# A change to a kernel

A Trainium2 kernel in raw Bass for eight cores. Each change is traced through the code before it is run; then its result is given, and at the end why.

## The inputs

From the reference program:

~~~python
D_MODEL = 1024
BATCH = 8
SEQ = 2048
DEPTH = 2
DEC_BATCH = 128
DEC_SEQ = 8
PAST_LEN = 16384
PAGE_SIZE = 128
MIX_WIDTH = D_MODEL
POOL_WIDTH = MIX_WIDTH // 2
CONV_WIDTH = MIX_WIDTH - POOL_WIDTH
POOL_WINDOWS = (2, 4, 8, 16)
N_POOL_GROUPS = len(POOL_WINDOWS)
POOL_GC = POOL_WIDTH // N_POOL_GROUPS
POOL_BUF = max(POOL_WINDOWS) - 1
CONV_K = 3
CONV_BUF = CONV_K - 1
N_CONV_HEADS = 8
D_FF = 4 * D_MODEL
PLE_DIM = 256
IN_COLS = POOL_WIDTH + 3 * CONV_WIDTH
EPS = 1e-6
kernel_name = "hybrid_pool_shortconv_decoder_step"
def setup_inputs(seed: int = 0) -> dict:
    key = jax.random.key(seed)
    ks = jax.random.split(key, 24)
    n = lambda k, s, sc=1.0: jax.random.normal(k, s, jnp.float32) * sc
    return {
        "x_prompt": n(ks[0], (BATCH, SEQ, D_MODEL)),
        "x_sample": n(ks[1], (DEC_BATCH, DEC_SEQ, D_MODEL)),
        "state_pool": n(ks[2], (DEPTH, DEC_BATCH, POOL_BUF, POOL_WIDTH)),
        "state_conv": n(ks[3], (DEPTH, DEC_BATCH, CONV_BUF, CONV_WIDTH)),
        "p_prompt": n(ks[4], (DEPTH, BATCH, SEQ, PLE_DIM)),
        "p_sample": n(ks[5], (DEPTH, DEC_BATCH, DEC_SEQ, PLE_DIM)),
        "norm_mix": 1.0 + n(ks[6], (DEPTH, D_MODEL), 0.05),
        "w_in": n(ks[7], (DEPTH, D_MODEL, IN_COLS), D_MODEL ** -0.5),
        "pool_w": n(ks[8], (DEPTH, N_POOL_GROUPS, POOL_GC, POOL_GC), POOL_GC ** -0.5),
        "pool_scale": 1.0 + n(ks[9], (DEPTH, POOL_WIDTH), 0.1),
        "conv_w": n(ks[10], (DEPTH, CONV_K, CONV_WIDTH), CONV_K ** -0.5),
        "conv_b": n(ks[11], (DEPTH, CONV_WIDTH), 0.02),
        "w_out": n(ks[12], (DEPTH, MIX_WIDTH, D_MODEL), MIX_WIDTH ** -0.5),
        "norm_mlp": 1.0 + n(ks[13], (DEPTH, D_MODEL), 0.05),
        "w_up": n(ks[14], (DEPTH, D_MODEL, D_FF), D_MODEL ** -0.5),
        "w_down": n(ks[15], (DEPTH, D_FF, D_MODEL), D_FF ** -0.5),
        "norm_ple": 1.0 + n(ks[16], (DEPTH, D_MODEL), 0.05),
        "w_ple_gate": n(ks[17], (DEPTH, D_MODEL, D_MODEL), D_MODEL ** -0.5),
        "w_ple_proj": n(ks[18], (DEPTH, PLE_DIM, D_MODEL), PLE_DIM ** -0.5),
        "norm_f": 1.0 + n(ks[19], (D_MODEL,), 0.05),
    }
~~~

## The kernel

This version passes the check below. Parts that the changes do not touch are left out, as marked.

~~~python
import numpy as np
from contextlib import ExitStack
import concourse.bass as bass
import concourse.mybir as mybir
from concourse.bass_utils import run_bass_kernel_spmd
F32 = mybir.dt.float32
BF16 = mybir.dt.bfloat16
AF = mybir.ActivationFunctionType
ALU = mybir.AluOpType
NCORES = 8
D = 1024
KT = 8
# ... lines 13 to 16 left out
DEPTH = 2
# ... lines 18 to 25 left out
TW = [512, 512, 512, 512, 128]
TOFF = [0, 512, 1024, 1536, 2048]
NTOK = SEQ + NS
NT = 5
SMP = 4
NSLOT = 9
# ... lines 32 to 38 left out
def by_tile():
    return [(c, t) for grp in ([0, SMP], [1], [2], [3]) for c in range(KT) for t in grp]
def by_column():
# ... lines 42 to 48 stand in the diff
COMPLETES = {2: (0, 0), 3: (0, 1), 4: (1, 0), 7: (1, 1)}
FIRST_PART = {2: 1, 7: 5, 3: 6}
WEIGHT_SUM_OF = {5: 1, 6: 2, 7: 3, 3: 4}
TOKEN_SUM_OF = {5: 1, 6: 2, 7: 3, 4: 4}
def mlp_groups(l):
    return [(kind, l, q, p, two) for p in range(2) for q in range(4) for kind in ("uprod", "prod") for two in TWOS]
def group_keys(group):
    kind, l, q, p, two = group
    products = [(kind, l, q, p, mp, i) for i in PRODUCTS for mp in two]
    sample = [({"uprod": "up", "prod": "down"}[kind], l, q, c, SMP) for c in range(2 * two[0], 2 * two[0] + 4)] if p == 0 else []
    return sample + products if group == mlp_groups(l)[0] else products + sample
def mlp_keys(l):
    return [key for group in mlp_groups(l) for key in group_keys(group)]
def group_of(key):
    kind, l, q, p, mp, i = key
    return kind, l, q, p, TWOS[mp // 2]
def neighbour(group, by):
# ... lines 66 to 71 stand in the diff
def gate_order(l):
    alone = lambda t: [(c, t) for c in range(KT)]
    woven = []
# ... lines 75 to 92 left out
def weight_blocks():
    out = []
    for l in range(DEPTH):
        for half in range(2):
            out += [("in", l, part * 2 + half) for part in (0, 2, 3, 1)]
        out += [("out", l, i) for i in range(4)]
        for n in range(8):
            out += [("up", l, n * 4 + i) for i in range(2)]
            out += [("sum", l, i) for i in range(2)] if n == 0 else []
            out += [("up", l, n * 4 + i) for i in range(2, 4)]
            out += [("down", l, n * 4 + i) for i in range(4)]
        out += [("ple", l, 0)] + [("gate", l, i) for i in range(4)]
    return out
BLOCKS = weight_blocks()
BLOCK_NO = {b: i for i, b in enumerate(BLOCKS)}
def block_of(key):
    kind, l = key[0], key[1]
# ... lines 110 to 112 left out
    if kind in ("up", "down"):
        return (kind, l, key[2] * 4 + key[3] // 2)
    if kind in ("uprod", "prod"):
        return ({"uprod": "up", "prod": "down"}[kind], l, key[3] * 16 + key[2] * 4 + key[4])
    if kind == "ple":
        return ("ple", l, 0)
    return (kind, l, key[2] // 2)
def gathers(nm):
    return nm[2] != SMP and nm[:2] != ("mix", 0) and nm != ("fin", DEPTH - 1, 3) and not (nm[0] == "ple" and nm[2] in (2, 3))
def reduced(nm):
    return nm[2] == SMP and nm[0] in ("mlp", "ple")
def bunched(nm):
    return nm in (("mix", 1, SMP), ("fin", DEPTH - 1, SMP))
class Plan:
    def __init__(self):
        self.now, self.later, self.n = 0.0, [], 0
        self.bank, self.prior, self.held = {}, {}, set()
# ... lines 130 to 132 left out
        self.at = None
        self.slot, self.loads, self.slot_user, self.free = {}, {}, [None] * NSLOT, [True] * NSLOT
        self.before_load = {}
        self.issued, self.limit = 4, 4
        self.sums, self.rooted, self.waiting = {}, {}, {}
        self.lay_out()
    def take_bank(self, key, hold=False):
# ... lines 140 to 148 left out
        if key[0] in ("in", "out", "up", "down", "gate", "ple"):
            self.slot_user[self.slot[block_of(key)]] = key
        return b
    def more(self, limit=None):
# ... lines 153 to 160 stand in the diff
                self.loads.setdefault(self.at, []).append(blk)
            self.issued += 1
    def done_with(self, *blks):
        for blk in blks:
            self.free[self.slot[blk]] = True
            self.more()
    def put(self, *step):
        self.steps.setdefault(self.at, []).append(step)
# ... lines 169 to 171 left out
    def advance(self, by):
        to = self.now + by
        while self.later:
            it = min(self.later, key=lambda z: z[:2])
            if it[0] > to:
                break
# ... lines 178 to 187 left out
    def unit(self, key, t, n=KT):
        self.at = key
        self.advance(n * (TW[t] / 2400.0 + 0.0025))
    def follow(self, nm, k, wait, lag, pace, gap=1.5, then=None, head=None, slow=0.0, late=0.3, behind=None):
# ... lines 192 to 260 left out
        self.at = "end"
        self.drain()
    def first_half(self):
# ... lines 264 to 267 left out
        def group(g, t, banks):
# ... lines 269 to 283 left out
        self.at = ("first", "lead", 1)
# ... lines 285 to 289 left out
        self.at = ("first", "end", 1)
# ... lines 291 to 297 left out
        group(1, 3, (4, 2, 6, 0))
        self.next_bank = 3
        self.at = ("in", 0, "b", 1, 3)
        self.done_with(*BLOCKS[0:4])
    def in_stage(self, l):
        if l == 0:
            self.first_half()
        for half in in_halves(l):
            for grp in in_groups(l):
                if half == 1 and grp == [2]:
                    self.folds(l)
                for g in (2 * half, 2 * half + 1):
# ... lines 310 to 316 left out
            self.done_with(*[block_of(("in", l, p, 2 * half, 0)) for p in PARTS])
    def folds(self, l):
        def one(i):
            for gp in range(2):
                self.take_bank(("fold", l, i, gp))
                self.put("fold", l, i, gp)
        for i in range(4):
            self.after(2.0 + 2.5 * i, lambda i=i: one(i))
    def out_stage(self, l):
        def sums():
            for n, (j, half) in enumerate([(j, half) for j in range(1, 5) for half in range(2)]):
                self.after(0.6 + 0.7 * n, lambda j=j, half=half: self.put("tokens", "uprod", l, 0, 0, j, half))
        for c, t in by_tile():
            key = ("out", l, c, t)
            self.take_bank(key)
# ... lines 332 to 344 stand in the diff
        self.oldest = True
        for k in range(KT):
            self.follow(("mlp", l, 2), k, 6.0 + 7.0 * k, 5.0, 5.0, gap=6.0, slow=3.0)
            self.follow(("mlp", l, 3), k, 64.0 + 7.0 * k, 5.0, 5.0, gap=6.0, slow=3.0)
        tokens = [(j, half) for j in range(1, 5) for half in range(2)]
        for key in keys:
            small = key[0] in ("up", "down")
            if small:
                self.take_bank(key)
                if key[:3] == ("down", l, 3):
                    self.follow(("ple", l, SMP), key[3], 2.0, 8.0, 5.0, gap=6.0, late=5.0)
            else:
                kind, _, q, p, mp, i = key
                chain = ({"uprod": "uchain", "prod": "chain"}[kind], l, q, p, mp, CHAIN[i])
                if i in (1, 5, 2):
                    self.open.add(self.take_bank(chain))
                self.slot_user[self.slot[block_of(key)]] = key
                if i in WEIGHT_SUM_OF:
# ... lines 363 to 370 stand in the diff
            if not small and i in (4, 3, 2):
                self.open.discard(self.bank[chain])
                self.closed[self.bank[chain]] = self.now
            if last[block_of(key)] == key:
                self.done_with(block_of(key))
            if key == ("down", l, 3, KT - 1, SMP):
                for k in range(KT):
                    self.follow(("ple", l, 0), k, 12.0 + 6.0 * k, 5.0, 5.0, gap=6.0, slow=3.0)
                    self.follow(("ple", l, 1), k, 66.0 + 6.0 * k, 5.0, 5.0, gap=6.0, slow=3.0)
# ... lines 380 to 387 stand in the diff
            joined = ("fin" if last else "mix", l if last else l + 1, 1) if t == SMP else None
            nm = ("fin", l, t) if last else ("mix", l + 1, t)
            self.take_bank(("gate", l, c, t))
            self.take_bank(("ple", l, c, t))
            if last:
                later = t == 3 and on_pool(c, t)
                pace = {SMP: 0.5, 1: 1.1, 2: 1.3, 3: 0.6}.get(t, 2.0)
                self.follow(nm, c, max(3.0, 10.7 - 0.86 * c) if t == 0 else 4.4 if later else 3.0, 3.5 if t == 3 else 4.5, pace, gap=1.0 if t == 3 else 1.5, then="store", head=joined)
            else:
                pace = 0.9 if t == SMP else 2.4 if t == 3 else 2.0
                self.follow(nm, c, max(3.0, 10.7 - 0.86 * c) if t == 0 else 3.0, 4.5, pace, gap=10.0 if t == 3 else 1.5, head=joined,
                            slow=3.0 if t == 3 else 0.0)
            self.unit(("gate", l, c, t), t, 10)
            if c % 2 and t == 3:
                self.done_with(("gate", l, c // 2))
                if c == KT - 1:
                    self.done_with(("ple", l, 0))
PLAN = Plan()
def norm_column(nm):
    return {"mix": V_NMIX + nm[1] * 8, "mlp": V_NMLP + nm[1] * 8, "ple": V_NPLE + nm[1] * 8, "fin": V_NF}[nm[0]]
class Signal:
    def __init__(self, nc, es, name, known, by=1):
        self.sem, self.name, self.by, self.n = es.enter_context(nc.semaphore(name)), name, by, 0
        self.known, self.seen = None if known is None else known[name], {}
    def up(self, key=None):
        self.n += self.by
        self.seen[key] = self.n
        return self.by
    def at(self, key):
        return 1 if self.known is None else self.known[key]
def program(known):
    nc = bass.Bass("TRN2", target_bir_lowering=False)
    dt_in = lambda name, shape: nc.dram_tensor(name, shape, F32, kind="ExternalInput").ap()
    dt_out = lambda name, shape: nc.dram_tensor(name, shape, F32, kind="ExternalOutput").ap()
# ... lines 422 to 434 left out
    y_p = dt_out("y_p", [4, 128, KT, 512])
    y_s = dt_out("y_s", [128, KT, NS])
    npp = dt_out("npp", [DEPTH, 128, 4, POOL_BUF])
# ... lines 438 to 443 stand in the diff
    with es:
        sb = lambda name, shape, dt: es.enter_context(nc.sbuf_tensor(name, shape, dt))
        h = [sb(f"h{t}", [128, KT, TW[t]], F32) for t in range(NT)]
        xn = [sb(f"xn{t}", [128, KT, TW[t]], BF16) for t in range(NT)]
        fm_all = sb("fm", [128, KT * NTOK], BF16)
        fm = [fm_all[:, KT * TOFF[t]:KT * (TOFF[t] + TW[t])].rearrange("p (k n) -> p k n", k=KT) for t in range(NT)]
        ring = sb("ring", [128, NSLOT, KT * 256], BF16)
# ... lines 451 to 475 left out
        TOKENS = {"uprod": {1: in_pE[:, 0:2048], 2: in_pE[:, 2048:4096], 4: in_arena[:, 0:2048]},
                  "prod": {1: spare[:, 0:2048], 2: spare[:, 2048:4096], 4: spare[:, 4096:6144]}}
        PART = [{1: af(1024, 512), 5: af(1536, 512), 6: spare[:, 6144:7168].bitcast(F32)},
# ... lines 479 to 484 left out
        first_sq += [fm[t][:, k, :] for t in (2, 3) for k in (2, 3)]
        made = []
        def signal(name, by=1):
            made.append(Signal(nc, es, name, known, by))
            return made[-1]
        full = signal("full")
        sq, root, cE, cCV, zf, part, relu, fsq, sig, fold, scaled = [signal(n) for n in ("sq", "root", "cE", "cCV", "zf", "part", "relu", "fsq", "sig", "fold", "scaled")]
        sqv, xnd, cvp, win, tap, hres, tsum, whole, fsv, wsv, prod, pws, summed = [signal(n) for n in ("sqv", "xnd", "cvp", "win", "tap", "hres", "tsum", "whole", "fsv", "wsv", "prod", "pws", "summed")]
        const, add, eh_in, eh_out, kE, kS, kCV, cvh, hpool, rooted, wsum = [signal(n) for n in ("const", "add", "eh_in", "eh_out", "kE", "kS", "kCV", "cvh", "hpool", "rooted", "wsum")]
# ... lines 494 to 499 stand in the diff
        vcol = lambda c: vec[:, c:c + 1]
        stored_before = {SMP: 0, 2: SMP, 3: 1}
        root_copy = {2: Z_T, 3: EH[:].rearrange("p a b -> p (a b)")[:, 0:512]}
        def wcol(blk, cc, k):
            o = (cc * KT + k) * 128 if blk[0] == "in" else k * 256 + cc * 128
# ... lines 505 to 514 stand in the diff
                blk = block_of((kind, l, q, p, mp, 1))
                s = slot_in[plan.slot[blk]]
                e.wait_ge(s.sem, s.at(blk))
# ... lines 518 to 533 stand in the diff
            if j == 3:
# ... lines 535 to 541 stand in the diff
            name, l, t = nm
            if name == "mlp":
                return hres, ("out", l, k, t)
            if name == "ple":
                return hres, ("down", l, 3, k, SMP) if t == SMP else completing("prod", l, 3, k, t)
            lg = l if name == "fin" else l - 1
            return (hpool, (lg, k, t)) if on_pool(k, t) else (hres, ("gate", lg, k, t))
        def read_by(key):
# ... lines 550 to 557 left out
            if kind in ("out", "down"):
                return hres, key
            if kind == "chain":
                return hres, ("prod",) + key[1:5] + ({"a": 4, "b": 3, "e": 2}[key[5]],)
            if kind == "uchain":
                _, l, q, p, mp, ch = key
                return (fsq, ("up", l, q, 2 * mp + 1, PAIRS[p][0])) if ch == "a" else (whole, ("uprod",) + key[1:5] + ({"b": 3, "e": 2}[ch],))
            if kind == "up":
                return fsq, key
            if kind == "gate":
                return sig, key
            if kind == "ple":
                _, l, c, t = key
                return (prod, (l, c, t)) if on_pool(c, t) else (hres, ("gate", l, c, t))
# ... lines 572 to 574 left out
        gathered = [("mlp", 0), ("ple", 0), ("mix", 1), ("mlp", 1), ("ple", 1), ("fin", 1)]
# ... lines 576 to 611 left out
        def tensor_program(e):
# ... lines 613 to 617 left out
            def weights_in(key, cc):
                blk = block_of(key)
                s = slot_in[plan.slot[blk]]
                e.wait_ge(s.sem, s.at(blk))
                if cc and BLOCK_NO[blk] < 4:
                    e.wait_ge(late_in[BLOCK_NO[blk]].sem, late_in[BLOCK_NO[blk]].at(blk))
            def product(key, cc, act, t, ready=None, n=KT):
                b, tw, blk = bank[key], TW[t], block_of(key)
# ... lines 626 to 630 left out
                mm.then_inc(full.sem, full.up(key))
# ... lines 632 to 635 left out
            def warm(i, n):
# ... lines 637 to 640 left out
                mm.then_inc(full.sem, full.up(key))
            def sum_squares(nm, q, first, last, k=None):
                b, tw = bank[("stat", nm)], TW[nm[2]]
                mm = e.matmul(ps[b][:, 0:tw], lhsT=ones[:], rhs=q[:, 0:tw], start=first, stop=last)
                mm.then_inc(full.sem, full.up(("stat", nm, k)))
            def behind(key):
                for step in steps.get(key, ()):
# ... lines 648 to 667 left out
                    elif step[0] == "fold":
                        _, l, i, gp = step
                        blk = ("out", l, i)
                        s = slot_in[plan.slot[blk]]
                        bank_free(step)
                        if gp == 0:
                            e.wait_ge(s.sem, s.at(blk))
# ... lines 675 to 679 left out
                        mm.then_inc(full.sem, full.up(step))
# ... lines 681 to 700 left out
            def lead(t, order):
                for i, k in order:
# ... lines 703 to 710 left out
                    if k == KT - 1:
                        mm.then_inc(full.sem, full.up(key))
            def share(key):
                kind, l, q, p, mp, i = key
                chain = ({"uprod": "uchain", "prod": "chain"}[kind], l, q, p, mp, CHAIN[i])
                group, blk, b = group_of(key), block_of(key), bank[chain]
# ... lines 717 to 720 left out
                else:
                    before = key[:5] + (IN_CHAIN_BEFORE[i],)
                    if kind == "prod":
                        e.wait_ge(hres.sem, hres.at(before))
                    elif i == 4:
                        e.wait_ge(whole.sem, whole.at(before))
# ... lines 727 to 730 left out
                if i in WEIGHT_SUM_OF:
                    s, at = weight_sum_ready(WEIGHT_SUM_OF[i], group, mp)
                    e.wait_ge(s.sem, s.at(at))
                if mp == 0 and (kind == "prod" or q == 0):
                    if i in TOKEN_SUM_OF:
                        e.wait_ge(tsum.sem, tsum.at((kind, l, q, p, TOKEN_SUM_OF[i], 1)))
# ... lines 737 to 743 stand in the diff
                    if i in WEIGHT_SUM_OF:
                        w = weight_sum(l, WEIGHT_SUM_OF[i], mp)[:, k * 128:k * 128 + 128]
                    else:
                        w = weight_part(blk, 1 if i == 4 else 0, 0 if i == 1 else 1)[:, k, :]
# ... lines 748 to 752 left out
                mm.then_inc(full.sem, full.up(key))
# ... lines 754 to 779 left out
            for l in range(DEPTH):
# ... lines 781 to 801 left out
                for key in mlp_keys(l):
                    if key[0] in ("uprod", "prod"):
                        share(key)
                    else:
# ... lines 806 to 808 left out
                        if key[0] == "down" and c == 0:
                            e.wait_ge(fsq.sem, fsq.at(("up", l, q, KT - 1, t)))
                        product(key, c % 2, xn if key[0] == "up" else fm, t, normed(("mlp", l, t)) if key[:4] == ("up", l, 0, 0) else None)
                    behind(key)
                for c, t in gate_order(l):
# ... lines 814 to 824 left out
                    mm.then_inc(full.sem, full.up(key2))
                    behind(key)
            behind("end")
        def scalar_program(e):
            def take_root(nms):
                for nm in nms:
                    b, tw = bank[("stat", nm)], TW[nm[2]]
                    e.wait_ge(full.sem, full.at(("stat", nm, KT - 1 if nm[:2] == ("mix", 0) else None)))
# ... lines 833 to 842 left out
            def behind(key):
                for step in steps.get(key, ()):
                    if step[0] == "sq":
# ... lines 846 to 852 left out
                        if not gathers(nm):
                            if k == 0 and nm[0] == "fin":
                                e.wait_ge(full.sem, full.at(("gate", DEPTH - 1, KT - 1, 0)))
# ... lines 856 to 868 left out
                    elif step[0] == "fold":
                        _, l, i, gp = step
                        e.wait_ge(full.sem, full.at(step))
                        e.activation(out=ring[:, plan.slot[("out", l, i)], gp * 512:gp * 512 + 512], in_=ps[bank[step]][:], func=AF.Copy).then_inc(fold.sem, fold.up(step))
            def first_squares(nm, ks):
# ... lines 874 to 878 left out
                for k in ks:
                    e.wait_ge(x_part(t, k).sem, 16)
                    n = 8 * t + k
                    if n >= 10:
                        m = n - 10
                        e.wait_ge(full.sem, full.at(("stat", ("mix", 0, m // 8), m % 8)))
                    e.activation(out=first_sq[n % 10], in_=h[t][:, k, :], func=AF.Square).then_inc(sq.sem, sq.up((nm, k)))
            def copy_u(x):
                l, g, t = x
                b, tw = bank[("in", l, "u", g, t)], TW[t]
                e.wait_ge(full.sem, full.at(("in", l, "u", g, t)))
                was = u_before(x)
                if was:
                    e.wait_ge(win.sem, win.at(was))
                    if was[2] == SMP:
                        e.wait_ge(eh_out.sem, eh_out.at(was))
                    else:
                        e.wait_ge(kE.sem, kE.at(was))
# ... lines 897 to 900 left out
            def copy_c(x):
                l, g, t = x
                b, tw = bank[("in", l, "c", g, t)], TW[t]
                e.wait_ge(full.sem, full.at(("in", l, "c", g, t)))
                was = c_before(x)
                if was:
                    e.wait_ge(tap.sem, tap.at(("y",) + was))
                    e.wait_ge(kCV.sem, kCV.at(was))
                    e.wait_ge(zf.sem, zf.at(was))
                if x == (1, 0, 0):
                    e.wait_ge(prod.sem, prod.at((0, 7, 3)))
# ... lines 912 to 916 left out
            def first_tap(x):
# ... lines 918 to 921 left out
                was = c_last(x)
                if was:
                    e.wait_ge(tap.sem, tap.at(("y",) + was))
# ... lines 925 to 966 left out
            for l in range(DEPTH):
# ... lines 968 to 981 left out
                def copy_part(key):
                    kind, _, q, p, mp, i = key
                    group = neighbour(group_of(key), -1)
                    while group and group[0] != "uprod":
                        group = neighbour(group, -1)
                    if group:
                        _, _, wq, wp, two = group
                        dm, dt = COMPLETES[{1: 2, 5: 7, 6: 3}[i]]
                        s, at = squared(l, wq, 2 * two[mp % 2] + dm, PAIRS[wp][dt])
                        e.wait_ge(s.sem, s.at(at))
                    elif (i, mp % 2) == (1, 0):
                        e.wait_ge(tap.sem, tap.at(("y",) + last_in(l)))
                        e.wait_ge(kCV.sem, kCV.at(last_in(l)))
                    elif (i, mp % 2) == (5, 1):
                        e.wait_ge(st_nps.sem, st_nps.at(l))
                    elif (i, mp % 2) == (6, 1) and l + 1 < DEPTH:
                        e.wait_ge(pws.sem, pws.at(l + 1))
                    e.wait_ge(full.sem, full.at(key))
                    e.activation(out=PART[mp % 2][i], in_=ps[bank[("uchain", l, q, p, mp, CHAIN[i])]][:], func=AF.Copy).then_inc(part.sem, part.up(key))
                def relu_squared(q, p, two, i):
                    dm, dt = COMPLETES[i]
                    t = PAIRS[p][dt]
                    for mp in two:
                        key = ("uprod", l, q, p, mp, i)
                        if i == 4:
                            e.wait_ge(full.sem, full.at(key))
                            x = ps[bank[("uchain", l, q, p, mp, "a")]][:]
                        else:
                            e.wait_ge(whole.sem, whole.at(key))
                            x = PART[mp % 2][FIRST_PART[i]]
                        e.activation(out=x, in_=x, func=AF.Relu).then_inc(relu.sem, relu.up(key))
                    for mp in two:
                        key = ("uprod", l, q, p, mp, i)
                        x = ps[bank[("uchain", l, q, p, mp, "a")]][:] if i == 4 else PART[mp % 2][FIRST_PART[i]]
                        e.wait_ge(relu.sem, relu.at(key))
                        e.activation(out=tokens_of("prod", p)[dt][:, 2 * mp + dm, :], in_=x, func=AF.Square).then_inc(fsq.sem, fsq.up(("up", l, q, 2 * mp + dm, t)))
                for key in mlp_keys(l):
                    if key[0] == "uprod":
# ... lines 1020 to 1027 stand in the diff
                        e.wait_ge(full.sem, full.at(key))
                        e.activation(out=x, in_=x, func=AF.Relu).then_inc(relu.sem, relu.up(key))
                        e.wait_ge(relu.sem, relu.at(key))
                        e.activation(out=fm[t][:, c, :], in_=x, func=AF.Square).then_inc(fsq.sem, fsq.up(key))
                    behind(key)
                for c, t in gate_order(l):
                    key = ("gate", l, c, t)
                    b, tw, i = bank[key], TW[t], g_turns[key]
                    e.wait_ge(full.sem, full.at(key))
                    if i >= 2:
                        e.wait_ge(prod.sem, prod.at(g_keys[i - 2][1:]))
# ... lines 1039 to 1044 left out
        def vector_program(e):
            def apply(nm, k):
# ... lines 1047 to 1057 left out
                e.scalar_tensor_tensor(out=dst, in0=h[t][:, k, :], scalar=vcol(norm_column(nm) + k), in1=ps[b][:, 0:tw],
                                       op0=ALU.mult, op1=ALU.mult).then_inc(xnd.sem, xnd.up((nm, k)))
            def behind(key):
                for step in steps.get(key, ()):
                    if step[0] == "apply" and not applied_on_pool(step[1], step[2]):
# ... lines 1063 to 1069 stand in the diff
                        e.wait_ge(sq.sem, sq.at((nm, KT - 2)))
                        e.tensor_reduce(out=ssum7, in_=sqs[:, 0:KT - 1, :].rearrange("p k n -> p n k"), axis=mybir.AxisListType.X, op=ALU.add).then_inc(summed.sem, summed.up())
                        e.wait_ge(sq.sem, sq.at((nm, KT - 1)))
                        e.wait_ge(summed.sem, summed.n)
                        e.tensor_tensor(out=ssum[:], in0=ssum7, in1=sqs[:, KT - 1, :], op=ALU.add).then_inc(summed.sem, summed.up(nm))
            def token_sums(kind, l, q, p, j, half):
                lo, hi = tokens_of(kind, p)
                k = 2 * half
                block = lambda x, lower: x[:, 4 * lower + k:4 * lower + k + 2, :].rearrange("p k n -> p (k n)")
                T = lambda j: token_sum(j, kind, p, k, 2)
                if kind == "uprod":
                    if (p, j, half) == (0, 1, 0):
                        e.wait_ge(kE.sem, kE.at((l, 3, 3)))
                        e.wait_ge(eh_out.sem, eh_out.at((l, 3, SMP)))
                        e.wait_ge(kS.sem, kS.at((l, 3, 2)))
                        e.wait_ge(kCV.sem, kCV.at(last_in(l)))
                    if (j, half) == (1, 0):
# ... lines 1087 to 1093 stand in the diff
                    e.wait_ge(tsum.sem, tsum.at((kind, l, q, p, j // 2, half)))
                a = block(lo, 1) if j == 4 else block(hi, 0 if j == 1 else 1)
                b = {1: block(lo, 0), 3: block(hi, 0)}[j] if j % 2 else T(j // 2)
                e.tensor_tensor(out=T(j), in0=a, in1=b, op=ALU.subtract).then_inc(tsum.sem, tsum.up((kind, l, q, p, j, half)))
            def product_cv(x):
# ... lines 1099 to 1101 left out
                e.wait_ge(full.sem, full.at(("in", l, "v", g, t)))
                if t == SMP:
                    c3 = cv_tok(CV_of(x))[:, :, CONV_BUF:CR]
                    e.tensor_tensor(out=c3, in0=c3, in1=rows(ps[b][:, 0:tw]), op=ALU.mult).then_inc(cvp.sem, cvp.up(x))
                else:
                    c2 = CV_of(x)[:, CONV_BUF:CONV_BUF + tw]
                    e.tensor_tensor(out=c2, in0=c2, in1=ps[b][:, 0:tw], op=ALU.mult).then_inc(cvp.sem, cvp.up(x))
            def windows(x):
# ... lines 1110 to 1114 left out
                if t == SMP:
                    tok = lambda T: e_tok(T)[:, :, POOL_BUF:ER]
                    prev, n, out = e_tok(E)[:, :, POOL_BUF - 1:ER - 1], NSEQ * ER, rows(fm[t][:, g, :])
                else:
                    tok = lambda T: T[:, HE:HE + tw]
                    prev, n, out = E[:, HE - 1:HE + tw - 1], HE + tw, fm[t][:, g, :]
# ... lines 1121 to 1145 left out
                e.scalar_tensor_tensor(out=out, in0=tok(src), scalar=1.0 / w, in1=tok(E), op0=ALU.mult, op1=ALU.subtract).then_inc(win.sem, win.up(x if t else None))
                if t == 0:
# ... lines 1148 to 1150 left out
                    e.tensor_tensor(out=src[:, HE:HE + w - 1], in0=src[:, HE:HE + w - 1], in1=invcnt[:, 0:w - 1], op=ALU.mult).then_inc(win.sem, win.up())
                    e.wait_ge(win.sem, win.n)
                    e.tensor_tensor(out=out[:, 0:w - 1], in0=src[:, HE:HE + w - 1], in1=E[:, HE:HE + w - 1], op=ALU.subtract).then_inc(win.sem, win.up(x))
            def rest_of_conv(x):
# ... lines 1155 to 1158 left out
                for o in (1, 0):
                    if o == 0:
                        e.wait_ge(tap.sem, tap.n)
                    e.scalar_tensor_tensor(out=Z_T[:, 0:m], in0=CV_of(x)[:, o:o + m], scalar=vcol(cw + 4 * o), in1=Z_T[:, 0:m],
                                           op0=ALU.mult, op1=ALU.add).then_inc(tap.sem, tap.up())
                b = bank[("in", l, "b", g, t)]
                e.wait_ge(full.sem, full.at(("in", l, "b", g, t)))
                e.wait_ge(tap.sem, tap.n)
                if t == SMP:
                    e.tensor_tensor(out=rows(fm[t][:, 4 + g, :]), in0=cv_tok(Z_T)[:, :, 0:DSEQ], in1=rows(ps[b][:, 0:TW[t]]), op=ALU.mult).then_inc(tap.sem, tap.up(("y",) + x))
                else:
                    e.tensor_tensor(out=fm[t][:, 4 + g, :], in0=Z_T[:, 0:TW[t]], in1=ps[b][:, 0:TW[t]], op=ALU.mult).then_inc(tap.sem, tap.up(("y",) + x))
            def scale_pool_w(l, src):
                e.wait_ge(pw_in.sem, pw_in.at(l))
                for g in range(4):
                    e.tensor_scalar(out=pwb[:, g, :], in0=src[:, g * 128:(g + 1) * 128], scalar1=vcol(V_PSC + l * 4 + g), scalar2=0.5 if g == 0 else 1.0,
                                    op0=ALU.mult, op1=ALU.mult).then_inc(pws.sem, pws.up(l))
# ... lines 1176 to 1178 left out
            def first_square(t, k):
                n = 8 * t + k
                e.wait_ge(x_part(t, k).sem, 16)
                if n >= 10:
                    m = n - 10
                    e.wait_ge(full.sem, full.at(("stat", ("mix", 0, m // 8), m % 8)))
                e.tensor_tensor(out=first_sq[n % 10], in0=h[t][:, k, :], in1=h[t][:, k, :], op=ALU.mult).then_inc(sqv.sem, sqv.up((("mix", 0, t), k)))
# ... lines 1186 to 1217 left out
            for l in range(DEPTH):
                for half in in_halves(l):
                    for grp in in_groups(l):
                        for g in (2 * half, 2 * half + 1):
# ... lines 1222 to 1230 left out
                def residual(key, c, t):
                    e.wait_ge(full.sem, full.at(key))
                    e.tensor_tensor(out=h[t][:, c, :], in0=h[t][:, c, :], in1=ps[bank[key]][:, 0:TW[t]], op=ALU.add).then_inc(hres.sem, hres.up(key))
# ... lines 1234 to 1236 left out
                def whole_part(key):
                    kind, _, q, p, mp, i = key
                    x = PART[mp % 2][FIRST_PART[i]]
                    e.wait_ge(part.sem, part.at(key[:5] + (FIRST_PART[i],)))
# ... lines 1241 to 1250 stand in the diff
                    if key[0] == "down":
                        residual(key, key[3], SMP)
                    elif key[0] == "up":
                        behind(key)
                    elif key[0] == "uprod":
# ... lines 1256 to 1278 stand in the diff
                    tw, b2 = TW[t], bank[("ple", l, c, t)]
                    G = G_T[g_turns[key] % 2][:, 0:tw]
                    e.wait_ge(sig.sem, sig.at(key))
                    e.wait_ge(full.sem, full.at(("ple", l, c, t)))
                    if on_pool(c, t):
# ... lines 1284 to 1286 left out
                        e.tensor_tensor(out=TMP_T[i % 2][:, 0:tw], in0=G, in1=ps[b2][:, 0:tw], op=ALU.mult).then_inc(prod.sem, prod.up((l, c, t)))
                    else:
                        e.tensor_tensor(out=ps[b2][:, 0:tw], in0=G, in1=ps[b2][:, 0:tw], op=ALU.mult).then_inc(prod.sem, prod.up((l, c, t)))
                        e.wait_ge(prod.sem, prod.n)
                        e.tensor_tensor(out=h[t][:, c, :], in0=h[t][:, c, :], in1=ps[b2][:, 0:tw], op=ALU.add).then_inc(hres.sem, hres.up(key))
                    behind(key)
            behind("end")
        def gpsimd_program(e):
            def load(blk):
                kind, l, i = blk
                s = plan.slot[blk]
                user = plan.before_load[blk]
                if user:
                    e.wait_ge(full.sem, full.at(user))
                if kind == "in":
                    dst, src = ring[:, s, :].rearrange("p (c n) -> p c n", c=2), w_in[l, i].rearrange("c p n -> p c n")
                else:
                    w = w_ple[l] if kind == "ple" else {"out": w_out, "up": w_up, "down": w_down, "gate": w_gate}[kind][l, i % 16]
                    dst, src = ring[:, s, :], w.rearrange("p a b -> p (a b)")
                e.dma_start(out=dst, in_=src).then_inc(slot_in[s].sem, slot_in[s].up(blk))
            def behind(key):
                for step in steps.get(key, ()):
                    if step[0] == "add" and step[2]:
# ... lines 1310 to 1316 left out
                        if k == KT - 1:
                            out = sqa[:, n % 2, :]
                            if n >= 2:
                                e.wait_ge(full.sem, full.at(("stat", gathered[n - 2], None)))
                        e.tensor_tensor(out=out, in0=acc, in1=sqf[:, square_place(nm, k), :], op=ALU.add).then_inc(add.sem, add.up((nm, k)))
                    elif step[0] == "apply" and applied_on_pool(step[1], step[2]):
                        nm, k = step[1], step[2]
                        t = nm[2]
                        s = st_y[2 * (t % 2) + k // 4]
                        e.wait_ge(root.sem, root.at(("copy", nm)))
# ... lines 1327 to 1333 stand in the diff
            def head_u(x):
                l, g, t = x
                was = u_before(x)
                if was:
                    e.wait_ge(win.sem, win.at(was))
                if l == 1 and u_at[x] - u_at[(1, 0, 0)] < 4:
                    e.wait_ge(full.sem, full.at(("ple", 0, 7, 3)))
# ... lines 1341 to 1344 left out
                elif t == 0:
# ... lines 1346 to 1359 left out
            def head_cv(x):
                l, g, t = x
                was = c_before(x)
                if was:
                    e.wait_ge(tap.sem, tap.at(("y",) + was))
                if x == (1, 0, 0):
                    e.wait_ge(prod.sem, prod.at((0, 7, 3)))
# ... lines 1367 to 1403 left out
            for cc in range(2):
                for i in range(4):
# ... lines 1406 to 1408 left out
                    e.dma_start(out=ring[:, i, o], in_=w_in[l, n, cc]).then_inc(s.sem, s.up(BLOCKS[i]))
# ... lines 1410 to 1417 left out
            for l in range(DEPTH):
# ... lines 1419 to 1434 left out
                for key in mlp_keys(l):
                    behind(key)
                    if key == ("uprod", l, 3, 1, 3, 4):
                        e.wait_ge(full.sem, full.at(key))
                        e.dma_start(out=pT, in_=p_in[l]).then_inc(p_load.sem, p_load.up(l))
                for c, t in gate_order(l):
                    key = ("gate", l, c, t)
                    if on_pool(c, t):
                        e.wait_ge(prod.sem, prod.at((l, c, t)))
# ... lines 1444 to 1446 left out
        def sync_program(e):
# ... lines 1448 to 1478 left out
            for l in range(DEPTH):
# ... lines 1480 to 1484 left out
                e.wait_ge(eh_out.sem, eh_out.at((l, 3, SMP)))
                e.dma_start(out=nps[l], in_=EH[:]).then_inc(st_nps.sem, st_nps.up(l))
                e.dma_start(out=ncs[l], in_=CVH[:, l]).then_inc(st_ncs.sem, st_ncs.up(l))
# ... lines 1488 to 1493 stand in the diff
                behind(("gate", DEPTH - 1, c, t))
            behind("end")
# ... lines 1496 to 1518 left out
def kernel(x_prompt, x_sample, state_pool, state_conv, p_prompt, p_sample,
# ... lines 1520 to 1523 left out
    if _NC is None:
# ... lines 1525 to 1563 left out
~~~

## The check

Each version is built for the chip and then run in the instruction-level simulator with its race detector on. The run must end, and the outputs must be finite and agree with the reference within bounds. A version can fail by a data race, a semaphore race, a deadlock, NaN or inf, wrong values, a read of memory that it has not written, or a refusal by the build. The simulator fills memory that was never written with NaN and refuses most reads of bytes that still belong to an earlier tile.

## Change 1, to the kernel above

~~~diff
--- before.py
+++ after.py
@@ -42,7 +42,7 @@
     return [(c, t) for c in range(KT) for t in range(NT)]
 PAIRS = ((0, 1), (2, 3))
 TWOS = ((0, 1), (2, 3))
-PRODUCTS = (1, 5, 6, 2, 7, 3, 4)
+PRODUCTS = (1, 5, 6, 3, 7, 2, 4)
 CHAIN = {1: "a", 6: "a", 7: "a", 4: "a", 5: "b", 3: "b", 2: "e"}
 IN_CHAIN_BEFORE = {6: 1, 7: 6, 4: 7, 3: 5}
 ADDED_TO = {1: (0, 0), 2: (0, 0), 6: (0, 1), 3: (0, 1), 4: (1, 0), 5: (1, 1), 7: (1, 1)}
@@ -66,6 +66,8 @@
     groups = mlp_groups(group[1])
     n = groups.index(group) + by
     return groups[n] if 0 <= n < len(groups) else None
+def sums_on_vector(group, j):
+    return j == 3 and group[0] == "uprod"
 def completing(kind, l, q, c, t):
     p, mp = t // 2, c // 2
     return (kind, l, q, p, mp, {v: i for i, v in COMPLETES.items()}[c % 2, t % 2])
@@ -153,8 +155,16 @@
         if limit is not None:
             self.limit = limit
         while self.issued < min(self.limit, len(BLOCKS)) and any(self.free):
+            blk = BLOCKS[self.issued]
             s = self.free.index(True)
-            blk = BLOCKS[self.issued]
+            if blk[0] == "sum" and blk[2] == 0:
+                pairs = [i for i in range(NSLOT - 1) if self.free[i] and self.free[i + 1]]
+                if not pairs:
+                    break
+                s = pairs[0]
+            elif blk[0] == "sum":
+                s = self.slot["sum", blk[1], 0] + 1
+                assert self.free[s]
             self.slot[blk], self.free[s] = s, False
             self.before_load[blk] = self.slot_user[s]
             if blk[0] != "sum":
@@ -332,13 +342,11 @@
             if t not in (2, 3):
                 self.follow(("mlp", l, t), c, 0.0, 5.0, 1.0, behind=sums if t == 1 else None)
             if (c, t) == (2, 2):
-                self.put_first("sums", mlp_groups(l)[0])
+                for j in range(1, 5):
+                    self.put("sums", mlp_groups(l)[0], j)
             self.unit(key, t)
             if t == 3 and c % 2:
                 self.done_with(block_of(key))
-    def put_first(self, name, group):
-        for j in range(1, 5):
-            self.put(name, group, j)
     def mlp_stage(self, l):
         keys = mlp_keys(l)
         last = {block_of(key): key for key in keys}
@@ -363,8 +371,9 @@
                     self.slot_user[self.slot[("sum", l, mp % 2)]] = key
             self.at = key
             if not small:
-                if mp % 2 and i in WEIGHT_SUM_OF and neighbour(group_of(key), 1):
-                    self.put("sums", neighbour(group_of(key), 1), WEIGHT_SUM_OF[i])
+                follower = neighbour(group_of(key), 1)
+                if mp % 2 and i in WEIGHT_SUM_OF and follower and follower[3] == 0:
+                    self.put("sums", follower, WEIGHT_SUM_OF[i])
                 if (kind, q, p) == ("prod", 3, 0) and mp % 2 and (mp == 3 or i == 4):
                     self.put("tokens", "uprod", l, 0, 1, *tokens.pop(0))
             self.unit(key, SMP if small else 0, KT if small else 4)
@@ -380,8 +389,8 @@
         self.done_with(("sum", l, 0), ("sum", l, 1))
         self.oldest = False
         for k in range(KT):
-            self.follow(("ple", l, 2), k, 0.3 + 1.0 * k, 5.0, 2.2)
-            self.follow(("ple", l, 3), k, 9.0 + 1.2 * k, 5.0, 2.2)
+            self.follow(("ple", l, 2), k, 0.5 + 1.4 * k, 5.0, 2.0)
+            self.follow(("ple", l, 3), k, 16.0 + 2.2 * k, 5.0, 1.5)
     def gate_stage(self, l):
         last = l == DEPTH - 1
         for c, t in gate_order(l):
@@ -438,6 +447,7 @@
     ncp = dt_out("ncp", [DEPTH, 128, 4, CONV_BUF])
     nps = dt_out("nps", [DEPTH, 128, 4, NSEQ * POOL_BUF])
     ncs = dt_out("ncs", [DEPTH, 128, 4, NSEQ * CONV_BUF])
+    kept_sums = nc.dram_tensor("kept_sums", [DEPTH, 16, 4, 128, 1024], BF16).ap()
     plan = PLAN
     bank, steps, loads = plan.bank, plan.steps, plan.loads
     es = ExitStack()
@@ -494,6 +504,8 @@
         slot_in = [signal(f"slot{i}", 16) for i in range(NSLOT)]
         late_in = [signal(f"late{i}", 16) for i in range(4)]
         x_in = [[signal(f"x{t}_{i}", 16) for i in range(n)] for t, n in enumerate((4, 4, 2, 2, 1))]
+        sum_out = [signal(f"sum_out{j}", 16) for j in range(1, 5)]
+        sum_in = [signal(f"sum_in{j}", 16) for j in range(1, 5)]
         vec_in, cvh_in, eh_load, pw_in, p_load = [signal(n, 16) for n in ("vec_in", "cvh_in", "eh_load", "pw_in", "p_load")]
         st_npp, st_ncp, st_nps, st_ncs = [signal(n, 16) for n in ("st_npp", "st_ncp", "st_nps", "st_ncs")]
         st_y = [signal(f"st_y{i}", 16) for i in range(4)]
@@ -505,10 +517,24 @@
             return ring[:, plan.slot[blk], o:o + 128]
         def weight_part(blk, cc, half):
             return ring[:, plan.slot[blk], :].rearrange("p (k c n) -> p k c n", k=KT, c=2)[:, 4 * half:4 * half + 4, cc, :]
-        def weight_sum(l, j, mp):
-            return ring[:, plan.slot[("sum", l, mp % 2)], (j - 1) * 512:j * 512]
+        def weight_sum(l, j, mp=None):
+            s = plan.slot["sum", l, 0]
+            both = ring[:, s:s + 2, :].rearrange("p a n -> p (a n)")[:, (j - 1) * 1024:j * 1024]
+            return both if mp is None else both[:, mp % 2 * 512:mp % 2 * 512 + 512]
         def weight_sum_ready(j, group, mp):
-            return (wsv, (group, mp, j)) if j == 3 else (wsum, (group, mp, j))
+            if group[3] == 1:
+                return sum_in[j - 1], group
+            return (wsv if sums_on_vector(group, j) else wsum), (group, mp, j)
+        def weight_sum_last_used(e, group, j, mps):
+            was = neighbour(group, -1)
+            if was is None:
+                e.wait_ge(full.sem, full.at(plan.before_load["sum", group[1], 0]))
+                e.wait_ge(full.sem, full.at(plan.before_load["sum", group[1], 1]))
+                return
+            for mp in mps:
+                e.wait_ge(full.sem, full.at(was[:4] + (was[4][mp % 2], {1: 5, 2: 6, 3: 7, 4: 3}[j])))
+            if was[3] == 0:
+                e.wait_ge(sum_out[j - 1].sem, sum_out[j - 1].at(was))
         def weight_sums(e, group, j):
             kind, l, q, p, two = group
             for mp in two:
@@ -518,16 +544,14 @@
                 square = lambda j: weight_sum(l, j, mp).rearrange("p (k n) -> p k n", k=4)
                 a11, a12, a21, a22 = [weight_part(blk, cc, half) for cc in range(2) for half in range(2)]
                 a, b, op = {1: (a21, a22, ALU.add), 2: (square(1), a11, ALU.subtract), 3: (a11, a21, ALU.subtract), 4: (a12, square(2), ALU.subtract)}[j]
-                was = neighbour(group, -1)
-                if was is None:
-                    user = plan.before_load[("sum", l, mp % 2)]
-                    e.wait_ge(full.sem, full.at(user))
-                else:
-                    e.wait_ge(full.sem, full.at(was[:4] + (was[4][mp % 2], {1: 5, 2: 6, 3: 7, 4: 3}[j])))
+                weight_sum_last_used(e, group, j, (mp,))
                 if j in (2, 4):
                     e.wait_ge(wsum.sem, wsum.at((group, mp, j // 2)))
                 done, at = weight_sum_ready(j, group, mp)
                 e.tensor_tensor(out=square(j), in0=a, in1=b, op=op).then_inc(done.sem, done.up(at))
+        def kept(group, j):
+            kind, l, q, p, two = group
+            return kept_sums[l, q * 4 + (kind == "prod") * 2 + two[0] // 2, j - 1]
         def tokens_of(kind, p):
             return [xn[t] for t in PAIRS[p]] if kind == "uprod" else [fm[0], fm[1]]
         def token_sum(j, kind, p, k, n=1):
@@ -535,7 +559,7 @@
                 return tokens_of(kind, p)[1][:, k:k + n, :].rearrange("p k n -> p (k n)")
             return TOKENS[kind][j][:, k * 512:k * 512 + n * 512]
         def squared(l, q, c, t):
-            return (fsv if t != SMP and (c % 2, t % 2) == (0, 1) else fsq), ("up", l, q, c, t)
+            return (fsv if t in (0, 2) and c in (0, 2) else fsq), ("up", l, q, c, t)
         def x_part(t, k):
             return x_in[t][k * len(x_in[t]) // KT]
         def norm_input(nm, k):
@@ -737,7 +761,7 @@
                     elif kind == "uprod":
                         e.wait_ge(xnd.sem, xnd.at((("mlp", l, PAIRS[p][1 if i == 3 else 0]), KT - 1)))
                     else:
-                        for c in {1: (3,), 2: (7,), 3: (6, 7)}[i]:
+                        for c in {1: (2, 3), 2: (6, 7), 3: (6, 7)}[i]:
                             s, at = squared(l, q, c, PAIRS[p][1 if i == 3 else 0])
                             e.wait_ge(s.sem, s.at(at))
                 for k in range(4):
@@ -1020,8 +1044,10 @@
                         _, _, q, p, mp, i = key
                         if i in (1, 5, 6):
                             copy_part(key)
-                        elif i in (2, 7, 4) and mp % 2:
+                        elif i in (3, 7, 4) and mp % 2:
                             relu_squared(q, p, TWOS[mp // 2], i)
+                        if (mp, i) == (3, 4):
+                            relu_squared(q, p, TWOS[1], 2)
                     elif key[0] == "up":
                         _, _, q, c, t = key
                         x = ps[bank[key]][:, 0:TW[t]]
@@ -1063,7 +1089,7 @@
                         apply(step[1], step[2])
                     elif step[0] == "tokens":
                         token_sums(*step[1:])
-                    elif step[0] == "sums" and step[2] == 3:
+                    elif step[0] == "sums" and sums_on_vector(step[1], step[2]):
                         weight_sums(e, *step[1:])
                     elif step[0] == "sum":
                         nm = step[1]
@@ -1087,7 +1113,7 @@
                         for t in PAIRS[p]:
                             e.wait_ge(xnd.sem, xnd.at((("mlp", l, t), KT - 1)))
                 else:
-                    for c, t in {1: ((k + 1, 0), (k, 1), (k + 1, 1)), 2: ((4 + k, 1), (5 + k, 1)), 3: (), 4: ((5 + k, 0),)}[j]:
+                    for c, t in {1: ((k, 0), (k + 1, 0), (k, 1), (k + 1, 1)), 2: ((4 + k, 1), (5 + k, 1)), 3: (), 4: ((4 + k, 0), (5 + k, 0))}[j]:
                         s, at = squared(l, q, c, PAIRS[p][t])
                         e.wait_ge(s.sem, s.at(at))
                 if j in (2, 4):
@@ -1241,10 +1267,10 @@
                     e.wait_ge(full.sem, full.at(key))
                     e.tensor_tensor(out=x, in0=x, in1=ps[bank[("uchain", l, q, p, mp, CHAIN[i])]][:], op=ALU.add).then_inc(whole.sem, whole.up(key))
                 def relu_squared(q, p, mp):
-                    t = PAIRS[p][1]
-                    x = PART[mp % 2][6]
-                    e.wait_ge(whole.sem, whole.at(("uprod", l, q, p, mp, 3)))
-                    e.scalar_tensor_tensor(out=fm[1][:, 2 * mp, :], in0=x, scalar=0.0, in1=x, op0=ALU.max, op1=ALU.mult).then_inc(fsv.sem, fsv.up(("up", l, q, 2 * mp, t)))
+                    t = PAIRS[p][0]
+                    x = PART[mp % 2][1]
+                    e.wait_ge(whole.sem, whole.at(("uprod", l, q, p, mp, 2)))
+                    e.scalar_tensor_tensor(out=fm[0][:, 2 * mp, :], in0=x, scalar=0.0, in1=x, op0=ALU.max, op1=ALU.mult).then_inc(fsv.sem, fsv.up(("up", l, q, 2 * mp, t)))
                 if l + 1 < DEPTH:
                     scale_pool_w(l + 1, Z_T)
                 for key in mlp_keys(l):
@@ -1256,23 +1282,25 @@
                         _, _, q, p, mp, i = key
                         if i in FIRST_PART:
                             whole_part(key)
-                        if i == 3 and mp % 2:
-                            relu_squared(q, p, mp - 1)
-                            relu_squared(q, p, mp)
-                            if mp == 3:
-                                for half in range(2):
-                                    token_sums("prod", l, q, p, 2, half)
-                        if (mp, i) in ((3, 2), (3, 7)):
-                            token_sums("prod", l, q, p, 1, 0 if i == 2 else 1)
+                        if (mp, i) == (1, 2):
+                            relu_squared(q, p, 0)
+                            relu_squared(q, p, 1)
+                        elif (mp, i) in ((3, 5), (3, 2)):
+                            for half in range(2):
+                                token_sums("prod", l, q, p, 1 if i == 5 else 2, half)
                         behind(key)
                     else:
                         _, _, q, p, mp, i = key
                         dm, dt = ADDED_TO[i]
                         x = h[PAIRS[p][dt]][:, 2 * mp + dm, :]
+                        if i in (2, 3, 7):
+                            e.wait_ge(hres.sem, hres.at(key[:5] + ({2: 1, 3: 6, 7: 5}[i],)))
                         e.wait_ge(full.sem, full.at(key))
                         e.tensor_tensor(out=x, in0=x, in1=ps[bank[("chain", l, q, p, mp, CHAIN[i])]][:], op=ALU.add).then_inc(hres.sem, hres.up(key))
-                        if mp < 2 and i in (6, 7):
-                            token_sums("prod", l, q, p, 3 if i == 6 else 4, mp)
+                        if (mp, i) in ((1, 5), (0, 6)):
+                            token_sums("prod", l, q, p, 3, 0 if i == 5 else 1)
+                        elif mp < 2 and i == 7:
+                            token_sums("prod", l, q, p, 4, mp)
                         behind(key)
                 for c, t in gate_order(l):
                     key = ("gate", l, c, t)
@@ -1327,7 +1355,7 @@
                         e.wait_ge(s.sem, s.at(stored_before[t]))
                         e.tensor_tensor(out=yt[t % 2][:, k, :], in0=h[t][:, k, :], in1=root_copy[t], op=ALU.mult).then_inc(rooted.sem, rooted.up((nm, k)))
                     elif step[0] == "sums":
-                        if step[2] != 3:
+                        if not sums_on_vector(step[1], step[2]):
                             weight_sums(e, *step[1:])
                 for blk in loads.get(key, ()):
                     load(blk)
@@ -1488,6 +1516,18 @@
                 if l + 1 < DEPTH:
                     e.wait_ge(tap.sem, tap.at(("y",) + last_in(l)))
                     e.dma_start(out=Z_T, in_=pool_w[l + 1].rearrange("p a b -> p (a b)")).then_inc(pw_in.sem, pw_in.up(l + 1))
+                for group in mlp_groups(l):
+                    for j in (1, 2, 4, 3):
+                        if group[3] == 0:
+                            for mp in group[4]:
+                                done, at = weight_sum_ready(j, group, mp)
+                                e.wait_ge(done.sem, done.at(at))
+                            e.dma_start(out=kept(group, j), in_=weight_sum(l, j)).then_inc(sum_out[j - 1].sem, sum_out[j - 1].up(group))
+                        else:
+                            weight_sum_last_used(e, group, j, group[4])
+                            e.wait_ge(sum_out[j - 1].sem, sum_out[j - 1].at(group[:3] + (0,) + group[4:]))
+                            e.dma_start(out=weight_sum(l, j), in_=kept(group, j)).then_inc(sum_in[j - 1].sem, sum_in[j - 1].up(group))
+                if l + 1 < DEPTH:
                     e.wait_ge(full.sem, full.at(("prod", l, 3, 1, 3, 4)))
                     e.dma_start(out=EH[:], in_=sp_in[l + 1]).then_inc(eh_load.sem, eh_load.up(l + 1))
             for c, t in gate_order(DEPTH - 1):
~~~

### Trace

1. The hunks in order.
 - `PRODUCTS`: 1,5,6,3,7,2,4 replaces 1,5,6,2,7,3,4.
 - New `sums_on_vector`: only j=3 of uprod groups.
 - `more`: the two sum blocks take adjacent ring slots.
 - `put_first` is inlined; follow-up sums are put only for groups with p=0; two `follow` timings change.
 - New DRAM `kept_sums`; eight semaphores `sum_out1..4`, `sum_in1..4`.
 - `weight_sum`, `weight_sum_ready`, `weight_sum_last_used`, `kept`: new layout and waits.
 - `squared`, the TensorE square waits, ScalarE and VectorE `relu_squared`, token sum waits and places, hres waits.
 - GpSimd takes the other sums; Sync stores and reloads sums.

2. Product order. Does any chain use a partial too early? `CHAIN` gives a = 1,6,7,4, b = 5,3, e = 2. In the new order 3 follows 5, and a keeps its order. Banks open at 1, 5, 2 and close at 4, 3, 2, so e opens sixth and closes at once. `FIRST_PART = {2: 1, 7: 5, 3: 6}`: part 6 is copied before product 3, part 1 before 2, part 5 before 7. `IN_CHAIN_BEFORE` still names earlier products. Closed.

3. Slot pairs. Can planning stall or hit the assert? With the block limit not binding (its lines are left out), layer 0 puts in-half 0 in slots 0-3, half 1 in 4-7, out0 in 8, then out1..3 and up0 in 0-3. When half 1 frees 4-7 one by one, up1 takes one, and whichever it takes, an adjacent pair remains among the other three. The two sum blocks are consecutive in `BLOCKS`, so nothing is issued between them and the assert holds. The other seven slots then cycle in FIFO order 3,4,7,8,0,1,2. After 64 up/down blocks, ple and gates take 4,7,8,0,1 and the four next in-blocks take 2,3,5,6. Half 1 of layer 1 gets 7,8,0,1; up1 takes one of these, and (7,8) or (0,1) remains. The pair exists before ("out",l,1,2), where the first sums run, and up0 and up1 precede the sums in `BLOCKS`. No stall appears.

4. Layout. `ring[:, s:s+2, :]` is 4096 elements; (j-1)*1024 for j=1..4 ends at 4096, with halves of 512 per mp%2. Slot s now holds j=1,2 of both mp, and `slot_user` still goes by mp%2. Is a reload early? The user of slot s ends as product 7 of mp=2 and of s+1 as 7 of mp=3. Last reads of j=1,2 are products 5 and 6 of mp=3, both before 7 of mp=2 in key order. The Trainium skill (TensorE page) states that matmuls start and complete in program order, so the reload is safe.

5. First sums: `was is None` waits for both `before_load` users, as the crossed layout requires. Closed.

6. Sums for p=0. Writing sum j for a group waits for the product of the previous group that used j (5,6,7,3 for j 1,2,3,4) and for `sum_out[j-1]` of that group. Sync waits for both mp before storing. So each `sum_out` has one DMA in flight: store g+1 needs the sum of g+1, which needed store g complete. Full counts are waited on, which is what the Trainium skill's DMA page requires. Does overwriting j=1 meet the read `square(1)` in j=2? GpSimd's own j=4 of the earlier group waits `wsum` of j=2, ahead of the next j=1. Closed.

7. Sums for p=1. The first reload has `was` = ("prod",l,3,0,(2,3)): it waits products and the last store; Sync had also waited for j=2 and j=4 done there, so their reads of squares 1 and 2 are over. Later reloads wait for the product that waited on the previous `sum_in`; one in flight. The source index q*4+kind*2+two covers 0..15 per layer, all written in p=0 under the same name, and the wait names that group's store. Both passes use the same weights, since `load` takes `i % 16`.

8. Sync queue. Could the loop block needed work? In layer 0 the EH load already waited for the last product, and the pool_w load stands ahead. In layer 1 stores of y come after. Order (1,2,4,3) matches products 5,6,3,7. A sum for g+1 depends only on stores of g, earlier in the queue. No cycle.

9. Squares. VectorE at uprod (1,2) writes c=0,2 of t=0/2 into `fm[0]`; `squared` gives fsv for exactly these. ScalarE takes 3, 7, 4 of both twos and 2 of mp 2,3 after key (3,4). `copy_part` for part 1 waits through `squared` with c=2*two: 0,2 fsv, 4,6 fsq. TensorE i=1 waits c=2 (fsv) and 3 (fsq); earlier columns lie lower on those counters. i=2 waits 6,7: ScalarE does product 4 first, then 2, so all four are covered.

10. Token sums. j=1 at (3,5) needs columns 0..3 of both tokens: the list names k and k+1 for each, all from the first two. j=2 at (3,2) needs columns 4..7 of the high token, from 3 and 7, which ScalarE squares at (3,3), (3,7) after wholes already issued by VectorE. j=3 overwrites the low half of `fm[1]` in place at prod (1,5), half 0, and (0,6), half 1; could a product still read that half raw? Product 3 reads columns 4..7 (its wait names 6,7), and T1 was waited for by T2. TensorE's product 7 waits only half 1, issued after half 0. j=4 at (0,7),(1,7) names both columns per half and precedes product 4.

11. Residuals. 2 after 1, 3 after 6, 7 after 5 add to the same h; new hres waits name just those earlier keys. The order in each pair holds in `PRODUCTS`.

12. Timings. Could the later ple follow of tile 3 (16.0 + 2.2k, last start 31.4) fall behind the gate key that needs it? A gate unit of 512 takes about 2.18; SMP plus tiles 0 and 1 take about 40. The weave in `gate_order` and the placing in `follow` are left out, so this stays unproved, with no printed conflict.

13. Legality: GpSimd touches only SBUF in the sums, the Sync DMAs are BF16 to BF16, and `kept_sums` is 32 MiB of DRAM. The default of `kind` is not shown.

14. No fault is established. The riskiest new access is the Sync reload into the sum slots at the p=0 to p=1 boundary, closed by `e.wait_ge(sum_out[j - 1].sem, sum_out[j - 1].at(was))` with the full waits above it. What remains open is the hidden timing of step 12. The forecast is a pass.

Verdict before the run: it passes the check (chance of passing: 77 in 100).

### Result

The version passed the check. It also gave the right result on a Trainium2 chip.

## Why change 1 passed

A near version failed with a data race:

~~~text
RaceCondition: Single-core race (core 0)
READ(h1) without proper synchronization with prior op WRITE(h1) which is DVE instruction #289, but this READ is only synchronized with DVE instructions through #286.
Prior Instruction I-14457 : DVE TensorTensor out=[dt.float32@h1_set:[[4096, 128], [1, 512]]] in=[dt.float32@h1_set:[[4096, 128], [1, 512]], dt.float32@ps1_set:[[512, 128], [1, 512]]] op=AluOpType.add  update:S[hres]++1
Current Instruction I-14462 : DVE TensorTensor out=[dt.float32@h1_set:[[4096, 128], [1, 512]]] in=[dt.float32@h1_set:[[4096, 128], [1, 512]], dt.float32@ps3_set:[[512, 128], [1, 512]]] op=AluOpType.add  update:S[hres]++1
~~~

From that version to this one:

~~~diff
--- before.py
+++ after.py
@@ -1294,4 +1294,6 @@
                         dm, dt = ADDED_TO[i]
                         x = h[PAIRS[p][dt]][:, 2 * mp + dm, :]
+                        if i in (2, 3, 7):
+                            e.wait_ge(hres.sem, hres.at(key[:5] + ({2: 1, 3: 6, 7: 5}[i],)))
                         e.wait_ge(full.sem, full.at(key))
                         e.tensor_tensor(out=x, in0=x, in1=ps[bank[("chain", l, q, p, mp, CHAIN[i])]][:], op=ALU.add).then_inc(hres.sem, hres.up(key))
~~~

The place most easily broken is the pair of adds that VectorE makes into one column of h. Under `ADDED_TO`, products 6 and 3 both go to (0, 1). The old order 1, 5, 6, 2, 7, 3, 4 put product 7 between them. On TensorE product 7 waits `e.wait_ge(hres.sem, hres.at(before))`, and `IN_CHAIN_BEFORE` names 6, so `full` of product 3 came after add 6 had finished. The new order puts 3 directly after 6, and of the adds into h in its own group and mp, TensorE waits before product 3 only for those of 1 and 5. For the check, add 3 was therefore not ordered after add 6 when it read h.

The near version's message shows this: two DVE adds on h1, the second ordered only through #286 while the write is #289. It does not name products, but h1 is `PAIRS[0][1]`, so at p=0 the pairs that add into it are 6, 3 and 5, 7. Pairs 5, 7 and 1, 2 stay ordered through TensorE's `hres` waits, which leaves 6 then 3.

The line that orders it is `e.wait_ge(hres.sem, hres.at(key[:5] + ({2: 1, 3: 6, 7: 5}[i],)))`. For the check, a same-engine read after write on VectorE needs a wait or an explicit drain; the Trainium skill's Vector engine page says that the DRAIN does not make it safe. The message agrees. The near version on a chip is not run.

The trace in hindsight. The forecast was right. Step 11 decided the place that could fail: it found the three waits and the order in each pair, but not that only 6 before 3 had lost its cover, through product 7 no longer standing between them; step 14 named the reload as the riskiest access instead. One false number: step 12, "A gate unit of 512 takes about 2.18"; 10 × (512/2400 + 0.0025) is about 2.16. Step 12 rested on left-out lines, `gate_order` and `follow`; the pass settles that doubt for this plan, as well as the unprinted `kind` default of step 13. Step 3's slot order assumed that the hidden limit does not bind.

To carry over. When a change reorders products whose results one engine adds into the same buffer, recheck for each pair of adds which wait ordered them before: here it came through another engine's wait on a product that no longer stands between.
